# A change to a kernel

A Trainium2 kernel in raw Bass. Each change is traced through the code before it is run; then its result is given, and at the end why.

## The inputs

From the reference program:

~~~python
D_MODEL = 1024
BATCH = 1
SEQ = 128
DEPTH = 2
DEC_BATCH = 1
DEC_SEQ = 256
PAST_LEN = 128
GRID_W = 64
HEAD_DIM = 64
NA_HEADS = 4
NA_WIN_H = 8
NA_WIN_W = 16
MLA_HEADS = 6
MLA_Q_RANK = 256
MLA_KV_RANK = 128
MLA_NOPE_DIM = 64
MLA_ROPE_DIM = 32
MLA_V_DIM = 64
MLA_QK_DIM = MLA_NOPE_DIM + MLA_ROPE_DIM
SWA_HEADS = 6
SWA_KV_HEADS = 2
SWA_WINDOW = 128
ROPE_BASE = 10000.0
Q_BLOCK = 128
N_EXPERTS = 16
N_EXPERT_GROUPS = 4
EXPERTS_PER_GROUP = N_EXPERTS // N_EXPERT_GROUPS
TOP_K = 2
D_EXPERT = 512
RMS_EPS = 1e-6
N_MOD = 6
NA_IN = 3 * NA_HEADS * HEAD_DIM
MLA_IN = MLA_Q_RANK + MLA_KV_RANK + MLA_ROPE_DIM
SWA_IN = (SWA_HEADS + 2 * SWA_KV_HEADS) * HEAD_DIM
IN_WIDTH = NA_IN + MLA_IN + SWA_IN
MIX_WIDTH = NA_HEADS * HEAD_DIM + MLA_HEADS * MLA_V_DIM + SWA_HEADS * HEAD_DIM
kernel_name = "hybrid_prefix_flow_trunk_step"
~~~

The reference program's inputs, by name, type and shape:

~~~text
x_prompt: float32 [1, 128, 1024]
x_sample: float32 [1, 256, 1024]
c: float32 [1, 1024]
cache_na_k: float32 [1, 2, 128, 4, 64]
cache_na_v: float32 [1, 2, 128, 4, 64]
cache_mla_ckv: float32 [1, 2, 128, 128]
cache_mla_kpe: float32 [1, 2, 128, 32]
cache_swa_k: float32 [1, 2, 128, 2, 64]
cache_swa_v: float32 [1, 2, 128, 2, 64]
c_ctx: float32 [1024]
w_ada: float32 [2, 1024, 6144]
b_ada: float32 [2, 6144]
g_attn: float32 [2, 1024]
w_in: float32 [2, 1024, 1824]
g_mla_q: float32 [2, 256]
w_mla_qb: float32 [2, 256, 576]
g_mla_kv: float32 [2, 128]
w_mla_kvb: float32 [2, 128, 768]
na_rpb: float32 [2, 4, 15, 31]
swa_sink: float32 [2, 6]
w_out: float32 [2, 1024, 1024]
g_ffn: float32 [2, 1024]
w_router: float32 [1024, 16]
b_router: float32 [16]
w_gate: float32 [2, 16, 1024, 512]
w_up: float32 [2, 16, 1024, 512]
w_down: float32 [2, 16, 512, 1024]
g_final: float32 [1024]
~~~

## The kernel

This version passes the check below. Parts that the changes do not touch are left out, as marked.

~~~python
from contextlib import ExitStack
import numpy as np
import concourse.bass as bass
from concourse import mybir
F32 = mybir.dt.float32
F32R = mybir.dt.float32r
BF16 = mybir.dt.bfloat16
I32 = mybir.dt.int32
ALU = mybir.AluOpType
ACT = mybir.ActivationFunctionType
AX = mybir.AxisListType
P = 128
D = 1024
KT = D // P
DEPTH = 2
TP = 128
TS = 256
T = TP + TS
NT = T // P
# ... lines 20 to 22 left out
HD = 64
NAH, NWH, NWW = 4, 8, 16
# ... lines 25 to 28 left out
NE, NG, EPG, TOPK = 16, 4, 4, 2
DE = 512
EPS = 1e-6
# ... lines 32 to 45 left out
ADA_FIRST = [(0, c) for c in range(4)]
# ... lines 47 to 66 left out
def constants():
# ... lines 68 to 90 left out
    a = angles(HD)
# ... lines 92 to 96 left out
    put("cosm", np.concatenate([cs, cs]), slice(ND, QKD))
    put("sinm", np.concatenate([-sn, sn]), slice(ND, QKD))
# ... lines 99 to 107 left out
    put("before", np.tile((e[None, :] < e[:, None]).astype(np.float32).reshape(1, 16), (P, 1)))
    put("tokid", i[:, None] + P * np.arange(NT)[None, :] - BIG)
    return c
def ada_jobs(chunks):
    rows, turned = [f"A{x}{c}" for x, c in chunks], [f"B{x}{c}" for x, c in chunks]
    return [rows[0]] + [j for pair in zip(rows[1:] + [None], turned) for j in pair if j]
def ada_in_step(i):
    if i % 3 == 2 or 2 * i // 3 + (i % 3 == 1) > len(ADA_ATT):
        return []
    k = 2 * (i // 3) + i % 3
    return ([f"B{x}{c}" for x, c in ADA_ATT[k - 1:k]] if k else []) + [f"A{x}{c}" for x, c in ADA_ATT[k:k + 1]]
# ... lines 119 to 125 stand in the diff
        n += ["rq0", "rq1", "rq2"] + [f"mv{t}" for t in range(4)] + ["rows1", "rows2"]
        for i in range(NS + LAG_PV):
            if i < NS:
                n.append(f"S{i}")
            if l == 0:
                n += ada_in_step(i)
            if 0 <= i - LAG_T < NS:
# ... lines 133 to 142 stand in the diff
        if wide:
            at += at % 2
        b = at % NB
        taken = [b, b + 1] if wide else [b]
        before = {busy[k] for k in taken if busy[k] is not None}
# ... lines 148 to 157 left out
LAG_PV = 3
PAIRED = {f"{k}{i}" for k in "ST" for i in range(len(STEPS))}
def heads(pair):
    return (("na", (2 * pair, 2 * pair + 1)) if pair < 2 else ("mla", (2 * pair - 4, 2 * pair - 3)) if pair < 5
# ... lines 162 to 167 stand in the diff
            return ctx.enter_context(nc.sbuf_tensor(name, shape, dt))
        def both(name, shape):
            with ExitStack() as first:
                plain = first.enter_context(nc.sbuf_tensor(name, shape, F32))
            return plain, sb(name + "_r", shape, F32R)
        def sem(name):
            return ctx.enter_context(nc.semaphore(name))
        ring, ring_r = zip(*(both(f"ring{i}", [P, CW]) for i in range(SLOTS)))
        cst = sb("cst", [P, KEPT_W])
        zT = sb("zT", [P, KT, T])
        hT = sb("hT", [P, KT, T])
        vT = sb("vT", [P, 2, P])
        modT = sb("modT", [P, DEPTH, 48, 2])
        gain = sb("gain", [P, 2, KT, 2])
        sil = sb("sil", [P, 3, 16])
        sil32 = sb("sil32", [P, KT, 32])
        arow = sb("arow", [P, 512])
        identb = sb("identb", [P, P], BF16)
# ... lines 186 to 192 stand in the diff
        brt = sb("brt", [P, NE])
        cnt = sb("cnt", [P, 4])
        cnti = sb("cnti", [P, 2], I32)
        idxg = sb("idxg", [P, NE + 1], I32)
        idxs = sb("idxs", [P, NE + 1], I32)
        gsl = sb("gsl", [P, NE])
        gcol = sb("gcol", [P, 2])
        wqb = sb("wqb", [P, 2, MH * QKD])
        wkvb = sb("wkvb", [P, MH * (ND + VD)])
# ... lines 202 to 204 left out
        def carve(n, base=None, src=work):
            if base is not None:
# ... lines 207 to 213 left out
        xrows = c3(carve(NT * D, 0), NT)
# ... lines 215 to 218 left out
        vna = c3(carve(4 * NAH * HD), 4)
# ... lines 220 to 224 left out
        swk = carve(TK)
        swv = c3(carve(4 * SKV * HD), 4)
        bm_at = at[0]
        bm = c3(carve(2 * NAH * TS), 2 * NAH)
# ... lines 229 to 234 stand in the diff
        csk = carve(SKV * HD)
        ckp = carve(QKD)
        sqm = c3(carve(3 * T), 3)
        cq = c3(carve(2 * T, pr_at), 2)
# ... lines 239 to 241 left out
        rows_o = hT[:, 6:8, :].rearrange("p a b -> p (a b)")[:, 0:4 * P + RD]
        grow = c3(carve(2 * D, 0), 2)
        xs_hi, xs_lo = (c3(carve(D, src=work_r), KT) for _ in range(2))
        ysb = c3(carve(2 * D), 2)
        sa = carve(DE)
        aT_hi, aT_lo = (c3(carve(DE, src=work_r), 4) for _ in range(2))
# ... lines 248 to 251 left out
        wr32 = c3(carve(KT * 32), KT)
        onehot = carve(2 * NT * EPG * P, 2 * D, work_r).rearrange("p (b t e s) -> p b t e s", b=2, t=NT, e=EPG)
# ... lines 254 to 256 left out
        assert at[0] <= 6 * D
        hrow = [grow[:, 0, :], grow[:, 1, :], carve(D, 6 * D)]
        rlog = carve(T)
        yl = carve(2 * NT * D, yl_at).rearrange("p (t k d) -> p t k d", t=NT, k=2)
# ... lines 261 to 263 left out
        ident, ones = cv("ident"), cv("ones")
        hscr = nc.dram_tensor("hscr", [T, D], F32, kind="Internal").ap()
        yscr = nc.dram_tensor("yscr", [TOPK * T, D], F32, kind="Internal").ap()
        bscr = nc.dram_tensor("bscr", [DEPTH * NAH * DRS, GW * TW], F32, kind="Internal").ap()
# ... lines 268 to 273 stand in the diff
        s_vec = sem("s_vec")
        s_swaf = sem("s_swaf")
        s_x = [sem(f"s_x{i}") for i in range(3)]
        s_chainv = sem("s_chainv")
        s_chaina = sem("s_chaina")
        s_chainp = sem("s_chainp")
        s_silx = sem("s_silx")
# ... lines 281 to 288 stand in the diff
        s_cache = sem("s_cache")
        s_lat = sem("s_lat")
        s_bs = sem("s_bs")
# ... lines 292 to 335 left out
        s_gf = {(l, p): [sem(f"s_g_{l}{p}{i}") for i in range(2)] for l in range(DEPTH) for p in range(1, PASSES)}
        s_scf = {(l, p): [sem(f"s_sc_{l}{p}{i}") for i in range(2)] for l in range(DEPTH) for p in range(1, PASSES)}
# ... lines 338 to 351 left out
        def fill_begin(j):
            for b, n in JOB[j][2]:
                nc.tensor.wait_ge(s_evac[b], n)
            return bank(j)
        def filled(j, ins):
            ins.then_inc(s_fill[JOB[j][0]], 1)
        def is_filled(eng, j):
            eng.wait_ge(s_fill[JOB[j][0]], JOB[j][1] + 1)
        def take(eng, j):
            is_filled(eng, j)
            return bank(j)
        def evac(j, ins):
            ins.then_inc(s_evac[JOB[j][0]], 1)
        def read_out(eng, j):
            eng.wait_ge(s_evac[JOB[j][0]], JOB[j][1] + 1)
        class Chain:
            def __init__(self, eng, s):
                self.eng, self.s, self.n = eng, s, 0
            def __call__(self, ins):
                self.n += 1
                ins.then_inc(self.s, 1)
# ... lines 373 to 382 left out
        def sel(cond):
            return slice(TP, T) if cond == 0 else slice(0, TP)
# ... lines 385 to 415 left out
        def _(sp):
# ... lines 417 to 525 left out
            for t in range(NT):
                read_out(sp, f"fo{t}0")
                read_out(sp, f"fo{t}1")
# ... lines 529 to 531 left out
            sp.wait_ge(s_store, 16 * 6 * DEPTH)
        @block.tensor
        def _(pe):
            mm = nc.tensor.matmul
            turn_ = nc.tensor.transpose
            def turn4(j, src):
                b = fill_begin(j)
# ... lines 539 to 550 stand in the diff
                    for k in range(nk):
# ... lines 552 to 560 stand in the diff
            filled("vecA", turn_(b[:, 0:P], vecs[:, 0, :], ident))
            b = fill_begin("vecB")
            filled("vecB", turn_(b[:, 0:30], vecs[0:30, 1, :], ident[0:30, 0:30]))
            for t in range(NT):
# ... lines 565 to 570 stand in the diff
                    kind, x, c = j[0], int(j[1]), int(j[2:])
                    if kind == "A":
                        w = arrived(pe, l, ("ada", x, c)).rearrange("p (k n) -> p k n", k=KT)
                        b = fill_begin((l, j))
                        for k in range(KT):
                            last = mm(b[32 * (k % 4):32 * (k % 4) + 32, :], sil32[:, k, :], w[:, k, :], start=(k < 4), stop=(k >= 4),
                                      skip_group_check=True)
                    else:
                        read_out(pe, (l, f"A{x}{c}"))
                        b = fill_begin((l, j))
                        for k in range(4):
# ... lines 582 to 590 stand in the diff
                    b = fill_begin((l, name))
# ... lines 592 to 606 stand in the diff
                proj("ckv", w, 0, KR)
                proj("kpe", w, KR - ND, QKD)
                proj("swk", w, KR + RD, P)
                for t in range(NT):
                    proj_rows(f"swv{t}", w, KR + RD + P, P, t)
                w = arrived(pe, l, ("in", 0)).rearrange("p (k n) -> p k n", k=KT)
                pe.wait_ge(s_sqm, 2 * l + 1)
                sums((l, "nqc"), sqm[:, 0:2, :], 2)
                proj("naq0", w, 0, P)
                pe.wait_ge(s_sqm, 2 * l + 2)
                sums((l, "nkc"), sqm[:, 2:3, :], 1)
                proj("naq1", w, P, P)
                spread((l, "nqb"), 4 * l + 2)
                proj("nak0", w, 2 * P, P)
                spread((l, "nkb"), 4 * l + 3)
                proj("nak1", w, 3 * P, P)
                read_out(pe, (l, "swk"))
                b = fill_begin((l, "rk"))
                filled((l, "rk"), mm(b[:, 0:TS], cv("rot"), swk[:, TP:T], start=True, stop=True))
                read_out(pe, (l, "kpe"))
                b = fill_begin((l, "rkp"))
                filled((l, "rkp"), mm(b[0:QKD, 0:TS], cv("rotm")[0:QKD, :], kpeT[0:QKD, TP:T], start=True, stop=True))
                w = arrived(pe, l, ("in", 3))[:, 0:KT * 384].rearrange("p (k n) -> p k n", k=KT)
                for i in range(3):
                    proj(f"swq{i}", w, i * P, P)
                pe.wait_ge(s_lat, 16 * 2 * (l + 1))
                read_out(pe, (l, "nqb"))
                for h in range(MH):
                    b = fill_begin((l, f"mq{h}"))
                    for k in range(2):
                        last = mm(b[0:QKD, 0:T], wqb[:, k, h * QKD:(h + 1) * QKD], cq[:, k, :], start=(k == 0), stop=(k == 1))
                    filled((l, f"mq{h}"), last)
                pe.wait_ge(s_cache, 16 * 6 * (l + 1))
                turn4((l, "cache1"), lambda k: (cnk[:, 0:P], cnk[:, P:2 * P], cck, csk)[k])
                b = fill_begin((l, "cache2"))
# ... lines 642 to 691 left out
                def turn(i):
                    fill_begin((l, f"T{i}"))
                    b = two_banks((l, f"T{i}"), 512)
                    for s in range(2):
                        pe.wait_ge(s_nrm, 2 * (l * NS + i) + s + 1)
                        for c in range(1 if STEPS[i][1] == 0 else 3):
                            last = turn_(b[:, s, c * P:(c + 1) * P], pr[(2 * i + s) % 6][:, c * P:(c + 1) * P], ident)
                    filled((l, f"T{i}"), last)
                def values(i):
                    pair, t = STEPS[i]
                    g, hs = heads(pair)
                    read_out(pe, (l, f"T{i}"))
# ... lines 704 to 706 left out
                    for k, c in enumerate(chunks):
                        for s, h in enumerate(hs):
                            o = bO[i // 3 % 2][64 * s:64 * s + 64, t * P:(t + 1) * P]
                            v = (vna[:, c, h * HD:(h + 1) * HD] if g == "na" else mv[:, c, h * VD:(h + 1) * VD] if g == "mla"
                                 else swv[:, c, s * HD:(s + 1) * HD])
                            last = mm(o, v, pt[i % 2][:, s, k * P:(k + 1) * P], start=(k == 0), stop=(k == len(chunks) - 1))
# ... lines 713 to 722 left out
                pe.wait_ge(s_o, 8 * (l + 1))
                for n in range(KT):
                    if n % 4 == 0:
                        w = arrived(pe, l, ("out", n // 4)).rearrange("p (k n) -> p k n", k=KT)
# ... lines 727 to 743 stand in the diff
                turn4((l, "hr00"), lambda k: hT[:, k, 0:P])
                read_out(pe, (l, "router"))
                b = fill_begin((l, "routerT"))
                for t in range(NT):
                    last = turn_(b[:, t * P:(t + 1) * P], rlog[:, t * P:(t + 1) * P], ident)
                filled((l, "routerT"), last)
                for i in range(1, 2 * NT):
                    t, h = divmod(i, 2)
                    turn4((l, f"hr{t}{h}"), lambda k: hT[:, 4 * h + k, t * P:(t + 1) * P])
# ... lines 753 to 756 left out
                b = fill_begin((l, "rank"))
                for t in range(NT):
                    for t2 in range(t):
                        mm(b[:, t * NE:(t + 1) * NE], ones, m[:, t2, :], start=(t2 == 0), stop=False)
                    mm(b[:, t * NE:(t + 1) * NE], cv("tri"), m[:, t, :], start=(t == 0), stop=True)
                for t in range(NT):
                    last = mm(b[:, 3 * NE:4 * NE], ones, m[:, t, :], start=(t == 0), stop=(t == NT - 1))
                filled((l, "rank"), last)
                for j in route[5:]:
                    ada(j)
                for bk in range(NB):
                    pe.wait_ge(s_evac[bk], sum(JOB[j][0] == bk for j in LIST[:LIST.index((l, "y00"))]))
                def experts(p):
                    n = PASSES * l + p
                    for q in range(NG):
                        pe.wait_ge(s_oneh, n * NG + q + 1)
                        for t in range(NT):
                            for e in range(EPG):
                                c = e * 4
                                last = mm(bS[q][:, c:c + 4], onehot[:, q % 2, t, e, :], vals[:, t, q * EPG + e, :],
# ... lines 777 to 845 left out
                pe.wait_ge(s_as, done * NE)
                pe.wait_ge(s_ys, done * NE)
                for t in range(NT):
# ... lines 849 to 859 stand in the diff
            A_ = nc.scalar.activation
            act.wait_ge(s_silx, 1)
            A_(sil[:, 1, :], sil[:, 0, :], ACT.Exp, scale=-1.0).then_inc(s_silx, 1)
            def copy(j, dst, n, rows=slice(0, P), scale=1.0):
                b = take(act, j)
                src = b[rows, 0:n]
                if len(dst.shape) == 3:
                    src = src.rearrange("p (a b) -> p a b", a=dst.shape[1])
# ... lines 868 to 885 stand in the diff
                    if before >= 0:
                        is_filled(act, (l, "B{}{}".format(*ADA_ALL[before])))
# ... lines 888 to 899 stand in the diff
                for t in range(NT):
                    copy((l, f"nav{t}"), vna[:, t, :], NAH * HD)
                copy((l, "kpe"), kpeT[0:QKD, 0:T], T, rows=slice(0, QKD))
# ... lines 903 to 910 left out
                for h in range(MH):
                    copy((l, f"mq{h}"), mq[0:QKD, h, :], T, rows=slice(0, QKD), scale=MSCALE)
                b = take(act, (l, "cache1"))
                A_(kna[:, :, T:TK], b[:, 0:2 * P].rearrange("p (a b) -> p a b", a=2), ACT.Copy)
                A_(ckvT[:, T:TK], b[:, 2 * P:3 * P], ACT.Copy)
                evac((l, "cache1"), A_(swk[:, T:TK], b[:, 3 * P:4 * P], ACT.Copy))
                copy((l, "cache2"), kpeT[0:QKD, T:TK], P, rows=slice(0, QKD))
                if l == 0:
                    act.wait_ge(s_bscr, 16)
                for qr in range(GR):
                    for h in range(NAH):
                        src = bass.AP(bscr.tensor, ((l * NAH + h) * DRS + GR - 1 - qr) * GW * TW + GW - 1,
                                      [[TW - 1, GW], [GW * TW, GR], [1, GW]])
                        dst = bm[GW * (qr % 2):GW * (qr % 2 + 1), NAH * (qr // 2) + h, :]
                        act.dma_start(dst.rearrange("p (r c) -> p r c", r=GR), src).then_inc(s_bmd, 16)
                for h in range(MH):
                    copy((l, f"mk{h}"), mk[0:ND, h, :], TK, rows=slice(0, ND))
# ... lines 928 to 930 left out
                b = take(act, (l, "rows2"))
                evac((l, "rows2"), A_(rows_o[:, 4 * P:4 * P + RD], b[:, ND:QKD], ACT.Copy))
                def exps(i):
# ... lines 934 to 945 left out
                    take(act, (l, f"S{i}"))
                    b = two_banks((l, f"S{i}"), n)
                    for s in range(2):
                        ins = A_(pr[(2 * i + s) % 6][:, 0:n], b[:, s], ACT.Exp, bias=st[:, r, 0, s:s + 1],
                                 accum_out=st[:, r, 1, s:s + 1])
                    evac((l, f"S{i}"), ins)
                    if pair >= 5:
                        A_(st[:, r, 3, :], st[:, r, 2, :], ACT.Exp).then_inc(s_snk, 1)
                def turned(i):
# ... lines 955 to 957 left out
                    take(act, (l, f"T{i}"))
                    evac((l, f"T{i}"), A_(pt[i % 2][:, :, 0:n], two_banks((l, f"T{i}"), n), ACT.Copy))
                for i in range(NS + LAG_T):
                    for j in ada_in_step(i) if l == 0 else []:
                        ada_row(l, j)
                    if i >= LAG_T:
# ... lines 964 to 971 stand in the diff
                copy((l, "router"), rlog, T)
                read_out(act, (l, "routerT"))
                A_(rw[:, 0, :], rw[:, 0, :], ACT.Exp, scale=-1.0).then_inc(s_rexp, 1)
                for t in range(NT):
                    copy((l, f"hr{t}0"), hrow[t][:, 0:512], 512)
                    copy((l, f"hr{t}1"), hrow[t][:, 512:1024], 512)
                    read_out(act, (l, f"hr{t}1"))
# ... lines 979 to 981 left out
                def experts(p):
                    n = PASSES * l + p
                    def upper(e, kind, slot, i=0, use=0):
# ... lines 985 to 990 left out
                        A_(w_hi[:, slot % 2, :], ring[slot][:], ACT.Copy).then_inc(s_hi, 1)
                    def tokens_upper(e):
                        act.wait_ge(s_xt, n * (NE + 1) + e + 1)
                        wait(act, s_gu, n * NE + e)
                        A_(xs_hi[:, 0:4, :], bX[0][:].rearrange("p (k s) -> p k s", k=4), ACT.Copy)
                        A_(xs_hi[:, 4:8, :], bX[1][:].rearrange("p (k s) -> p k s", k=4), ACT.Copy).then_inc(s_xh, 1)
                    def silu(e):
                        act.wait_ge(s_gd, n * NE + e + 1)
                        wait(act, s_at, n * NE + e)
                        A_(sa, bG[:], ACT.Silu).then_inc(s_sg, 1)
                    def turned_upper(e):
                        act.wait_ge(s_at, n * NE + e + 1)
                        wait(act, s_y, n * NE + e)
                        A_(aT_hi, bA[:].rearrange("p (k s) -> p k s", k=4), ACT.Copy).then_inc(s_ah, 1)
                    def rows_out(e, par, stored):
# ... lines 1006 to 1008 left out
                        A_(ysb[:, par, 512:1024], bY[1][:], ACT.Copy).then_inc(s_ys, 1)
# ... lines 1010 to 1049 left out
                            act.sem_inc(s, k)
                act.wait_ge(s_sc[0], (l + 1) * SC_PASS)
                act.wait_ge(s_sc[1], (l + 1) * SC_PASS)
                act.wait_ge(s_further, (PASSES - 1) * (l + 1))
# ... lines 1054 to 1061 stand in the diff
        def _(v):
            tt, ts, stt, tc = (nc.vector.tensor_tensor, nc.vector.tensor_scalar, nc.vector.scalar_tensor_tensor,
                               nc.vector.tensor_copy)
            chain = Chain(v, s_chainv)
            v.wait_ge(s_const, 16)
            tc(identb[:], ident)
            v.wait_ge(s_swaf, 16)
            tc(swab[:], swaf)
            for name, i, n in (("vecA", 0, P), ("vecB", 1, 30)):
                b = take(v, name)
                evac(name, tc(vT[:, i, 0:n], b[:, 0:n]))
            read_out(v, "vecB")
            tc(sil[:, 0, :], vT[:, 1, 0:16]).then_inc(s_silx, 1)
            v.wait_ge(s_silx, 2)
            chain(ts(sil[:, 2, :], sil[:, 1, :], 1.0, None, ALU.add))
            chain(nc.vector.reciprocal(sil[:, 1, :], sil[:, 2, :]))
            nc.vector.memset(sil32[:, :, 2:32], 0.0)
            tt(sil32[:, :, 0:2].rearrange("p k c -> p c k"), sil[:, 0, :].rearrange("p (c k) -> p c k", c=2),
               sil[:, 1, :].rearrange("p (c k) -> p c k", c=2), ALU.mult).then_inc(s_sil, 1)
            for t in range(NT):
                b = take(v, f"x{t}0")
# ... lines 1083 to 1107 stand in the diff
                    b = take(v, (l, j))
                    mod = modT[:, x, 4 * c:4 * c + 4, :]
                    partial = b[:].rearrange("p (j g r) -> p j r g", j=4, g=4)[:, :, 0:2, :]
                    evac((l, j), nc.vector.tensor_reduce(mod, partial, AX.X, ALU.add))
                    read_out(v, (l, j))
                    tt(mod, mod, vT[:, 0, x * 48 + 4 * c:x * 48 + 4 * c + 4].unsqueeze(2).to_broadcast([P, 4, 2]), ALU.add)\
                        .then_inc(s_mod, 1)
            def gains(l, which):
                a = 96 + 16 * which + l * KT
                g = vT[:, 0, a:a + KT].unsqueeze(2).to_broadcast([P, KT, 2])
                chain(ts(gain[:, which], modT[:, l, 24 * which + 8:24 * which + 16, :], 1.0, None, ALU.add))
# ... lines 1119 to 1144 stand in the diff
                gains(l, 0)
                normalise((l, "n1b"), l, 0)
                for i in range(2):
                    b = take(v, (l, f"cq{i}"))
                    ins = tc(cq[:, i, :], b[:, 0:T])
                    evac((l, f"cq{i}"), ins)
                read_out(v, (l, "cq1"))
                tt(sqm[:, 0:2, :], cq, cq, ALU.mult).then_inc(s_sqm, 1)
                b = take(v, (l, "ckv"))
                evac((l, "ckv"), tc(ckvT[:, 0:T], b[:, 0:T]))
                read_out(v, (l, "ckv"))
                tt(sqm[:, 2, :], ckvT[:, 0:T], ckvT[:, 0:T], ALU.mult).then_inc(s_sqm, 1)
                b = take(v, (l, "swk"))
                evac((l, "swk"), tc(swk[:, 0:T], b[:, 0:T]))
                read_out(v, (l, "swk"))
                rsqrt((l, "nqc"), QR)
                b = take(v, (l, "nqb"))
                for i in range(2):
                    ins = stt(cq[:, i, :], cq[:, i, :], vT[:, 1, 24 + 2 * l + i:25 + 2 * l + i], b[:, 0:T], ALU.mult, ALU.mult)
                evac((l, "nqb"), ins)
                rsqrt((l, "nkc"), KR)
                b = take(v, (l, "nkb"))
                evac((l, "nkb"), stt(ckvT[:, 0:T], ckvT[:, 0:T], vT[:, 1, 28 + l:29 + l], b[:, 0:T], ALU.mult, ALU.mult))
                def rope(j, x, swapped, angles, rows, tmp):
                    b = take(v, j)
                    cs, sn = (cv(a)[rows, :] for a in angles)
                    if len(x.shape) == 3:
                        cs = cs.unsqueeze(1).to_broadcast([cs.shape[0], x.shape[1], TS])
                        sn = sn.unsqueeze(1).to_broadcast([sn.shape[0], x.shape[1], TS])
                    evac(j, tt(tmp, swapped(b), sn, ALU.mult))
                    chain(tt(x, x, cs, ALU.mult))
                    return tt(x, x, tmp, ALU.add)
                full, mr = slice(0, P), slice(ND, QKD)
# ... lines 1178 to 1184 left out
                for i in range(3):
                    ins = rope((l, f"rq{i}"), swq[:, i, TP:T], lambda b: b[:, 0:TS], sw, full, ropet[:, 0, :])
                    if i < 2:
                        chain(ins)
                ins.then_inc(s_qkv, 1)
# ... lines 1190 to 1193 left out
                def top(i):
                    pair, t = STEPS[i]
                    r = i % 4
                    take(v, (l, f"S{i}"))
                    b = two_banks((l, f"S{i}"), P if t == 0 else T)
                    ins = nc.vector.tensor_reduce(st[:, r, 0, :], b, AX.X, ALU.max, negate=True)
                    if pair >= 5:
                        chain(ins)
                        chain(tt(st[:, r, 0, :], st[:, r, 0, :], nsink[:, l, pair - 5, :], ALU.min))
                        ins = tt(st[:, r, 2, :], st[:, r, 0, :], nsink[:, l, pair - 5, :], ALU.subtract)
                    ins.then_inc(s_max, 1)
                def norm(i):
# ... lines 1206 to 1208 left out
                    read_out(v, (l, f"S{i}"))
                    den = st[:, r, 1, :]
                    if pair >= 5:
                        v.wait_ge(s_snk, l * 9 + i - 14)
                        chain(tt(st[:, r, 5, :], den, st[:, r, 3, :], ALU.add))
                        den = st[:, r, 5, :]
                    chain(nc.vector.reciprocal(st[:, r, 4, :], den))
                    for s in range(2):
                        x = pr[(2 * i + s) % 6][:, 0:n]
                        ts(x, x, st[:, r, 4, s:s + 1], None, ALU.mult).then_inc(s_nrm, 1)
                def out(nth):
# ... lines 1220 to 1223 left out
                    tc(hT[:, pair, :], bO[nth % 2][:, 0:T]).then_inc(s_o, 1)
                for i in range(NS + LAG_PV + 1):
                    if i < NS:
                        top(i)
                    if 1 <= i <= NS:
                        norm(i - 1)
                    for j in ada_in_step(i) if l == 0 else []:
# ... lines 1231 to 1247 stand in the diff
                R = [rw[:, i, :] for i in range(12)]
                def g4(x):
                    return x.rearrange("p (g e) -> p g e", e=EPG)
                def te(x):
                    return x.rearrange("p (t e) -> p t e", t=NT)
                def spread4(x, which):
                    y = g4(x)
                    return (y.unsqueeze(2) if which == "i" else y.unsqueeze(3)).to_broadcast([P, y.shape[1], EPG, EPG])
                before = cv("before").rearrange("p (j i) -> p j i", j=EPG)
                def beaten(x, dst, n):
                    c1, c2 = cmp1[:, 0:n], cmp2[:, 0:n]
                    chain(tt(c1, spread4(x, "i"), spread4(x, "j"), ALU.is_equal))
                    chain(tt(c1, c1, before.unsqueeze(1).to_broadcast([P, n, EPG, EPG]), ALU.mult))
                    chain(tt(c2, spread4(x, "i"), spread4(x, "j"), ALU.is_gt))
                    chain(tt(c1, c1, c2, ALU.add))
                    chain(nc.vector.tensor_reduce(g4(dst), c1, AX.X, ALU.add))
                b = take(v, (l, "routerT"))
                evac((l, "routerT"), nc.vector.tensor_reduce(
                    te(R[0]), b[:, 0:T].rearrange("p (t g r) -> p t r g", t=NT, g=4)[:, :, 0:NE, :], AX.X, ALU.add))
                v.wait_ge(s_rexp, l + 1)
                chain(ts(R[1], R[0], 1.0, None, ALU.add))
                chain(nc.vector.reciprocal(R[2], R[1]))
                chain(tt(te(R[3]), te(R[2]), brt[:].unsqueeze(1).to_broadcast([P, NT, NE]), ALU.add))
                beaten(R[3], R[5], NT * NG)
                chain(ts(R[5], R[5], TOPK - 0.5, None, ALU.is_lt))
                chain(tt(R[6], R[3], R[5], ALU.mult))
                chain(nc.vector.tensor_reduce(R[7][:, 0:NT * NG], g4(R[6]), AX.X, ALU.add))
                beaten(R[7][:, 0:NT * NG], R[8][:, 0:NT * NG], NT)
                chain(ts(R[8][:, 0:NT * NG], R[8][:, 0:NT * NG], 0.5, None, ALU.is_lt))
                tt(g4(R[4]), g4(R[5]), R[8][:, 0:NT * NG].unsqueeze(2).to_broadcast([P, NT * NG, EPG]), ALU.mult)\
# ... lines 1278 to 1281 left out
                chain(tt(R[6], R[2], R[4], ALU.mult))
# ... lines 1283 to 1302 left out
                def experts(p):
                    n = PASSES * l + p
                    if p:
                        ts(rank, rank, -float(P), None, ALU.add).then_inc(s_rest, 1)
# ... lines 1307 to 1312 left out
                    def slots(q):
# ... lines 1314 to 1318 left out
                        nc.vector.tensor_reduce(gsl[:, c], sl[:, :, 2:4], AX.X, ALU.add).then_inc(s_slot, 1)
                    for q in range(NG):
                        if q >= 2:
                            slots(q - 2)
                        for t in range(NT):
                            ins = tt(onehot[:, q % 2, t], cv("iota").unsqueeze(1).to_broadcast([P, EPG, P]),
                                     rk[:, t, q * EPG:(q + 1) * EPG].unsqueeze(2).to_broadcast([P, EPG, P]), ALU.is_equal)
                        ins.then_inc(s_oneh, 1)
# ... lines 1327 to 1329 left out
                    def rest(e, kind, slot):
                        m = chunk_no(l, p, e, kind)
                        v.wait_ge(s_hi, m + 1)
                        tt(ring_r[slot][:], ring[slot][:], w_hi[:, slot % 2, :].bitcast(F32), ALU.subtract).then_inc(s_lo, 1)
                    def tokens_rest(e):
                        v.wait_ge(s_xh, n * (NE + 1) + e + 1)
                        for h in range(2):
                            ins = tt(xs_lo[:, 4 * h:4 * h + 4, :], bX[h][:].rearrange("p (k s) -> p k s", k=4),
                                     xs_hi[:, 4 * h:4 * h + 4, :].bitcast(F32), ALU.subtract)
                        ins.then_inc(s_xs, 1)
                    def activate(e, par):
# ... lines 1341 to 1344 left out
                        stt(sa, bU[:], gcol[:, par:par + 1], sa, ALU.mult, ALU.mult).then_inc(s_a, 1)
                    def turned_rest(e):
                        v.wait_ge(s_ah, n * NE + e + 1)
                        tt(aT_lo, bA[:].rearrange("p (k s) -> p k s", k=4), aT_hi.bitcast(F32), ALU.subtract).then_inc(s_as, 1)
# ... lines 1349 to 1384 left out
                def add_rows(t):
                    v.wait_ge(s_yl[t], 16 * TOPK * (l + 1))
                    tt(yl[:, t, 0, :], yl[:, t, 0, :], yl[:, t, 1, :], ALU.add).then_inc(s_ysum, 1)
                add_rows(0)
                for t in range(NT):
                    if t + 1 < NT:
                        add_rows(t + 1)
                    cond = 1 if t == 0 else 0
                    for h in range(2):
                        b = take(v, (l, f"y{t}{h}"))
                        for k in range(4):
                            x = zT[:, 4 * h + k, t * P:(t + 1) * P]
# ... lines 1397 to 1405 stand in the diff
        @block.gpsimd
        def _(g):
            g.dma_start(swaf, C_dram[:, KEPT_W:CONST_W]).then_inc(s_swaf, 16)
# ... lines 1409 to 1412 left out
            for l in range(DEPTH):
                g.dma_start(sinks[:, l, :], A["swa_sink"][l:l + 1, :].to_broadcast([P, SH])).then_inc(s_bs, 16)
            g.dma_start(brt[:], A["b_router"].rearrange("(o e) -> o e", o=1).to_broadcast([P, NE])).then_inc(s_bs, 16)
            g.dma_start(wr[:], A["w_router"].rearrange("(k p) e -> p k e", p=P)).then_inc(s_bs, 16)
            for i in range(DEPTH * NAH):
                g.dma_start(bpad[DRS * i:DRS * (i + 1), GW - NWW:GW + NWW - 1],
                            A["na_rpb"][i // NAH, i % NAH, NWH - GR:NWH + GR - 1, :]).then_inc(s_bp, 16)
            g.wait_ge(s_bp, 16 * DEPTH * NAH)
            nrow = DEPTH * NAH * DRS
            g.dma_start(bscr.rearrange("r (q c) -> r q c", q=GW), bpad[0:nrow, :].unsqueeze(1).to_broadcast([nrow, GW, TW]))\
                .then_inc(s_bscr, 16)
            for l in range(DEPTH):
                is_filled(g, "x21" if l == 0 else (l - 1, "y21"))
                if l == 0:
                    read_out(g, "vecB")
# ... lines 1428 to 1436 left out
                read_out(g, (l, "cache2"))
                nc.gpsimd.tensor_copy(mk[ND:QKD, :, :], kpeT[ND:QKD, :].unsqueeze(1).to_broadcast([RD, MH, TK])).then_inc(s_kpr, 1)
                read_out(g, (l, "rows2"))
# ... lines 1440 to 1446 left out
                g.wait_ge(s_bmd, 16 * GR * NAH * (l + 1))
# ... lines 1448 to 1505 left out
~~~

## The check

Each version is built for the chip and then run in the instruction-level simulator with its race detector on. The run must end, and the outputs must be finite and agree with the reference within bounds. A version can fail by a data race, a semaphore race, a deadlock, NaN or inf, wrong values, a read of memory that it has not written, or a refusal by the build. The simulator fills memory that was never written with NaN and refuses most reads of bytes that still belong to an earlier tile.

## Change 1, to the kernel above

~~~diff
--- before.py
+++ after.py
@@ -119,7 +119,7 @@
 def job_order():
     order = ["vecA", "vecB"] + [f"x{t}{h}" for t in range(NT) for h in range(2)]
     for l in range(DEPTH):
-        n = ["n1c"] + (ada_jobs(ADA_FIRST) if l == 0 else []) + ["n1b"]
+        n = (ada_jobs(ADA_FIRST) if l == 0 else []) + ["n1b"]
         n += ["cq0", "cq1"] + [f"nav{t}" for t in range(NT)] + ["ckv", "kpe", "swk"] + [f"swv{t}" for t in range(NT)]
         n += ["nqc", "naq0", "nkc", "naq1", "nqb", "nak0", "nkb", "nak1", "rk", "rkp", "swq0", "swq1", "swq2"]
         n += [f"mq{h}" for h in range(MH)] + ["cache1", "cache2", "rm0", "rm1", "rm2"] + [f"mk{h}" for h in range(MH)]
@@ -133,10 +133,10 @@
                 n.append(f"T{i - LAG_T}")
         n += [f"op{k}" for k in range(KT)]
         r = ada_jobs(ADA_ROUTE) if l == 0 else []
-        n += r[0:1] + ["n2c"] + r[1:3] + ["n2b", "router", "hr00", "routerT"] + [f"hr{t}{h}" for t in range(NT) for h in range(2)][1:]
+        n += r[0:3] + ["n2b", "router", "hr00", "routerT"] + [f"hr{t}{h}" for t in range(NT) for h in range(2)][1:]
         n += r[3:5] + ["rank"] + r[5:] + [f"y{t}{h}" for t in range(NT) for h in range(2)]
         order += [(l, j) for j in n]
-    order += ["nfc", "nfb"] + [f"fo{t}{h}" for t in range(NT) for h in range(2)]
+    order += ["nfb"] + [f"fo{t}{h}" for h in range(2) for t in range(NT)]
     at, signalled, busy, where = 0, [0] * NB, [None] * NB, {}
     for j in order:
         wide = j[1] in PAIRED if type(j) is tuple else False
@@ -162,6 +162,13 @@
             else ("swa", (pair - 5, pair - 2)))
 JOB = job_order()
 LIST = list(JOB)
+PIECES = 2 * NT
+def norm_no(l, which):
+    return 2 * l + which
+def squares_before(l, which):
+    return (PIECES + KT) * l + PIECES * which
+def roots_before(l, which):
+    return 4 * l + 3 * which
 def build(nc, A, C_dram, O):
     with ExitStack() as ctx:
         def sb(name, shape, dt=F32):
@@ -186,7 +193,6 @@
         swab = sb("swab", [P, 2 * TS], BF16)
         sinks = sb("sinks", [P, DEPTH, SH])
         ns = sb("ns", [P, 6, NT])
-        diag = sb("diag", [P, NT, P])
         st = sb("st", [P, 4, 6, 2])
         nsink = sb("nsink", [P, DEPTH, 3, 2])
         wr = sb("wr", [P, KT, NE])
@@ -229,6 +235,7 @@
         pr_at = at[0]
         pr5 = c3(carve(5 * T), 5)
         pr = [pr5[:, 0], pr5[:, 1], pr5[:, 2], pr5[:, 3], pr5[:, 4], kpeT[:, 0:T]]
+        sq_sum, sq_new = pr5[:, 0], [pr5[:, 1], pr5[:, 2]]
         pt = [c3(wqb[:].rearrange("p k n -> p (k n)")[:, 0:2 * T], 2), c3(wkvb[:, 0:2 * T], 2)]
         cnk = carve(NAH * HD, bm_at)
         cck = carve(KR)
@@ -268,6 +275,7 @@
         every_bank = ctx.enter_context(nc.psum_tensor("bank", [P, 8, 512], F32))
         banks = [every_bank[:, b, :] for b in range(8)]
         bO = banks[6:8]
+        bN = banks[7]
         bX, bG, bU, bA, bY = banks[0:2], banks[2], banks[3], banks[4], banks[5:7]
         bS = (bA, bG, bU, bY[0])
         s_const = sem("s_const")
@@ -281,8 +289,9 @@
         s_sil = sem("s_sil")
         s_mod = sem("s_mod")
         s_sq = sem("s_sq")
-        s_part = sem("s_part")
-        s_diag = sem("s_diag")
+        s_sqadd = sem("s_sqadd")
+        s_sum = sem("s_sum")
+        s_root = sem("s_root")
         s_xn = sem("s_xn")
         s_hv = sem("s_hv")
         s_ha = sem("s_ha")
@@ -539,12 +548,19 @@
                 for k in range(4):
                     last = turn_(b[:, k * P:(k + 1) * P], src(k), ident)
                 filled(j, last)
-            def partition_sums(j, n):
-                pe.wait_ge(s_part, n)
-                b = fill_begin(j)
+            def piece_sums(l, t, h):
+                pe.wait_ge(s_sq, squares_before(l, 0) + 2 * t + h + 1)
+                for k in range(4 * h, 4 * h + 4):
+                    last = mm(bN[:, t:t + 1], hT[:, k, t * P:(t + 1) * P], ones[:, 0:1], start=(k == 0), stop=(k == KT - 1))
+                if (t, h) == (NT - 1, 1):
+                    last.then_inc(s_sum, 1)
+            def sums_of_added(l):
+                pe.wait_ge(s_sqadd, (KT - 1) * (l + 1))
                 for t in range(NT):
-                    last = mm(b[:, t:t + 1], diag[:, t, :], ones[:, 0:1], start=True, stop=True)
-                filled(j, last)
+                    last = mm(bN[:, t:t + 1], sq_sum[:, t * P:(t + 1) * P], ones[:, 0:1], start=True, stop=True)
+                last.then_inc(s_sum, 1)
+            def h_ready(l, which, k):
+                pe.wait_ge((s_ha, s_hv)[k % 2], 4 * norm_no(l, which) + k // 2 + 1)
             def sums(j, sq, nk):
                 b = fill_begin(j)
                 for t in range(NT):
@@ -552,9 +568,11 @@
                         last = mm(b[:, t:t + 1], sq[:, k, t * P:(t + 1) * P], ones[:, 0:1], start=(k == 0), stop=(k == nk - 1))
                 filled(j, last)
             def spread(j, n):
-                pe.wait_ge(s_diag, n)
+                pe.wait_ge(s_root, n)
                 b = fill_begin(j)
-                filled(j, mm(b[:, 0:T], ones, diag[:].rearrange("p t q -> p (t q)"), start=True, stop=True))
+                for t in range(NT):
+                    last = mm(b[:, t * P:(t + 1) * P], ns[:, 1, t:t + 1].to_broadcast([P, P]), ident, start=True, stop=True)
+                filled(j, last)
             pe.wait_ge(s_const, 16)
             pe.wait_ge(s_vec, 16 * 8)
             b = fill_begin("vecA")
@@ -565,6 +583,9 @@
                 pe.wait_ge(s_x[t], 16)
                 for h in range(2):
                     turn4(f"x{t}{h}", lambda k: xrows[:, t, (4 * h + k) * P:(4 * h + k + 1) * P])
+            for t in range(NT):
+                for h in range(2):
+                    piece_sums(0, t, h)
             pe.wait_ge(s_sil, 1)
             for l in range(DEPTH):
                 def ada(j):
@@ -582,9 +603,11 @@
                             last = turn_(b[:, k * P:(k + 1) * P], arow[:, k * P:(k + 1) * P], ident)
                     filled((l, j), last)
                 route = ada_jobs(ADA_ROUTE) if l == 0 else []
-                def proj(name, w, c, m):
+                def proj(name, w, c, m, first_after=None):
                     b = fill_begin((l, name))
                     for k in range(KT):
+                        if first_after is not None:
+                            h_ready(l, first_after, k)
                         last = mm(b[0:m, 0:T], w[:, k, c:c + m], hT[:, k, :], start=(k == 0), stop=(k == KT - 1))
                     filled((l, name), last)
                 def proj_rows(name, w, c, m, t):
@@ -592,15 +615,12 @@
                     for k in range(KT):
                         last = mm(b[:, 0:m], hT[:, k, t * P:(t + 1) * P], w[:, k, c:c + m], start=(k == 0), stop=(k == KT - 1))
                     filled((l, name), last)
-                partition_sums((l, "n1c"), 2 * l + 1)
                 for j in ada_jobs(ADA_FIRST) if l == 0 else []:
                     ada(j)
-                spread((l, "n1b"), 4 * l + 1)
-                pe.wait_ge(s_hv, 2 * l + 1)
-                pe.wait_ge(s_ha, 2 * l + 1)
+                spread((l, "n1b"), roots_before(l, 0) + 1)
                 w = arrived(pe, l, ("in", 1)).rearrange("p (k n) -> p k n", k=KT)
                 for i in range(2):
-                    proj(f"cq{i}", w, NAH * HD + i * P, P)
+                    proj(f"cq{i}", w, NAH * HD + i * P, P, 0 if i == 0 else None)
                 for t in range(NT):
                     proj_rows(f"nav{t}", w, 0, NAH * HD, t)
                 w = arrived(pe, l, ("in", 2))[:, 0:KT * 416].rearrange("p (k n) -> p k n", k=KT)
@@ -727,17 +747,16 @@
                     proj(f"op{n}", w, (n % 4) * P, P)
                 for j in route[0:1]:
                     ada(j)
-                partition_sums((l, "n2c"), 2 * l + 2)
+                sums_of_added(l)
                 for j in route[1:3]:
                     ada(j)
-                spread((l, "n2b"), 4 * l + 4)
-                pe.wait_ge(s_hv, 2 * l + 2)
-                pe.wait_ge(s_ha, 2 * l + 2)
+                spread((l, "n2b"), roots_before(l, 1) + 1)
                 if l == 0:
                     pe.wait_ge(s_bs, 16 * 4)
                 pe.wait_ge(s_wr, 2 * (l + 1))
                 b = fill_begin((l, "router"))
                 for k in range(KT):
+                    h_ready(l, 1, k)
                     last = mm(b[32 * (k % 4):32 * (k % 4) + 32, 0:T], wr32[:, k, :], hT[:, k, :], start=(k < 4), stop=(k >= 4),
                               skip_group_check=True)
                 filled((l, "router"), last)
@@ -849,11 +868,15 @@
                     pe.wait_ge(s_ysum, l * NT + t + 1)
                     for h in range(2):
                         turn4((l, f"y{t}{h}"), lambda k: yl[:, t, 0, (4 * h + k) * P:(4 * h + k + 1) * P])
-            partition_sums("nfc", 2 * DEPTH + 1)
-            spread("nfb", 4 * DEPTH + 1)
-            pe.wait_ge(s_hv, 2 * DEPTH + 1)
-            for t in range(NT):
+                    if t:
+                        for h in range(2):
+                            piece_sums(l + 1, t - 1, h)
                 for h in range(2):
+                    piece_sums(l + 1, NT - 1, h)
+            spread("nfb", roots_before(DEPTH, 0) + 1)
+            for h in range(2):
+                pe.wait_ge(s_hv, 4 * norm_no(DEPTH, 0) + h + 1)
+                for t in range(NT):
                     turn4(f"fo{t}{h}", lambda k: hT[:, 4 * h + k, t * P:(t + 1) * P])
         @block.scalar
         def _(act):
@@ -868,18 +891,26 @@
                 evac(j, A_(dst, src, ACT.Copy, scale=scale))
             for t in range(NT):
                 copy(f"x{t}1", zT[:, 4:8, t * P:(t + 1) * P], 512)
-            def squares():
-                for k in range(0, KT, 4):
-                    last = A_(hT[:, k:k + 4, :], zT[:, k:k + 4, :], ACT.Square)
-                last.then_inc(s_sq, 1)
+            def piece_squares(written):
+                for t in range(NT):
+                    for h in range(2):
+                        read_out(act, written(t, h))
+                        x = slice(4 * h, 4 * h + 4), slice(t * P, (t + 1) * P)
+                        A_(hT[:, x[0], x[1]], zT[:, x[0], x[1]], ACT.Square).then_inc(s_sq, 1)
+            def squares_behind_out(l):
+                for n in range(KT):
+                    read_out(act, (l, f"op{n}"))
+                    if n >= 3:
+                        act.wait_ge(s_sqadd, (KT - 1) * l + n - 2)
+                    A_(sq_new[n % 2] if n else sq_sum, zT[:, n, :], ACT.Square).then_inc(s_sq, 1)
             def modulate(l, which):
-                act.wait_ge(s_xn, 2 * l + which + 1)
-                for k in range(4):
+                for k in range(0, KT, 2):
+                    act.wait_ge(s_xn, 4 * norm_no(l, which) + k // 2 + 1)
                     for cond in range(2):
                         x = hT[:, k, sel(cond)]
                         last = A_(x, x, ACT.Identity, bias=modT[:, l, 24 * which + k, cond:cond + 1],
                                   scale=gain[:, which, k, cond:cond + 1])
-                last.then_inc(s_ha, 1)
+                    last.then_inc(s_ha, 1)
             def ada_row(l, j):
                 if j[0] == "A":
                     before = ADA_ALL.index((int(j[1]), int(j[2:]))) - 1
@@ -888,12 +919,7 @@
                     copy((l, j), arow[:], 512)
             for l in range(DEPTH):
                 route = ada_jobs(ADA_ROUTE) if l == 0 else []
-                if l == 0:
-                    read_out(act, "x20")
-                    read_out(act, "x21")
-                else:
-                    read_out(act, (l - 1, "y21"))
-                squares()
+                piece_squares(lambda t, h: f"x{t}{h}" if l == 0 else (l - 1, f"y{t}{h}"))
                 for j in ada_jobs(ADA_FIRST) if l == 0 else []:
                     ada_row(l, j)
                 modulate(l, 0)
@@ -964,8 +990,7 @@
                         turned(i - LAG_T)
                     if i < NS:
                         exps(i)
-                read_out(act, (l, "op7"))
-                squares()
+                squares_behind_out(l)
                 for j in route[0:3]:
                     ada_row(l, j)
                 modulate(l, 1)
@@ -1054,8 +1079,7 @@
                 for t in range(NT):
                     for k in range(TOPK):
                         act.dma_start(yl[:, t, k, :], yscr[k * T + t * P:k * T + (t + 1) * P, :]).then_inc(s_yl[t], 16)
-            read_out(act, (DEPTH - 1, "y21"))
-            squares()
+            piece_squares(lambda t, h: (DEPTH - 1, f"y{t}{h}"))
             for t in range(NT):
                 copy(f"fo{t}0", xrows[:, t, 0:512], 512)
         @block.vector
@@ -1083,25 +1107,29 @@
                 evac(f"x{t}0", tc(zT[:, 0:4, t * P:(t + 1) * P], b[:].rearrange("p (a b) -> p a b", a=4)))
             read_out(v, "x20")
             read_out(v, "x21")
-            def feature_sums(n):
-                v.wait_ge(s_sq, n)
-                nc.vector.tensor_reduce(diag[:].rearrange("p t q -> p (t q)"), hT[:].rearrange("p k t -> p t k"), AX.X, ALU.add)\
-                    .then_inc(s_part, 1)
             def rsqrt(j, nfeat):
-                b = take(v, j)
+                if j in JOB:
+                    b = take(v, j)
+                else:
+                    v.wait_ge(s_sum, norm_no(*j) + 1)
+                    b = bN
                 x, y, t1, t2, xh = ns[:, 0, :], ns[:, 1, :], ns[:, 2, :], ns[:, 3, :], ns[:, 5, :]
-                evac(j, ts(x, b[:, 0:NT], 1.0 / nfeat, EPS, ALU.mult, ALU.add))
-                read_out(v, j)
+                ins = ts(x, b[:, 0:NT], 1.0 / nfeat, EPS, ALU.mult, ALU.add)
+                if j in JOB:
+                    evac(j, ins)
+                    read_out(v, j)
+                else:
+                    chain(ins)
                 chain(ts(ns[:, 4, :].bitcast(I32), x.bitcast(I32), 1, None, ALU.logical_shift_right))
                 ts(xh, x, -0.5, None, ALU.mult)
                 chain(ts(y.bitcast(I32), ns[:, 4, :].bitcast(I32), -1.0, 1597463007.0, ALU.mult, ALU.add))
-                for _ in range(3):
+                for i in range(3):
                     chain(tt(t1, y, y, ALU.mult))
                     chain(tt(t2, t1, xh, ALU.mult))
-                    chain(stt(y, t2, 1.5, y, ALU.add, ALU.mult))
-                for t in range(NT):
-                    ins = ts(diag[:, t, :], ident, y[:, t:t + 1], None, ALU.mult)
-                ins.then_inc(s_diag, 1)
+                    ins = stt(y, t2, 1.5, y, ALU.add, ALU.mult)
+                    if i < 2:
+                        chain(ins)
+                ins.then_inc(s_root, 1)
             def ada(l, j):
                 if j[0] == "B":
                     x, c = int(j[1]), int(j[2:])
@@ -1119,26 +1147,33 @@
                 chain(tt(gain[:, which], gain[:, which], g, ALU.mult))
             def normalise(j, l, which):
                 b = take(v, j)
-                half = b[:, 0:T].unsqueeze(1).to_broadcast([P, 4, T])
-                ins = tt(hT[:, 0:4, :], zT[:, 0:4, :], half, ALU.mult)
-                if l is not None:
-                    ins.then_inc(s_xn, 1)
-                evac(j, tt(hT[:, 4:8, :], zT[:, 4:8, :], half, ALU.mult))
-                read_out(v, j)
-                if l is None:
-                    for k in range(KT):
-                        ins = ts(hT[:, k, :], hT[:, k, :], vT[:, 1, 16 + k:17 + k], None, ALU.mult)
-                else:
-                    for k in range(4, KT):
-                        for cond in range(2):
-                            x = hT[:, k, sel(cond)]
-                            ins = ts(x, x, gain[:, which, k, cond:cond + 1], modT[:, l, 24 * which + k, cond:cond + 1],
-                                     ALU.mult, ALU.add)
+                def modulate(k):
+                    for cond in range(2):
+                        x = hT[:, k, sel(cond)]
+                        ins = ts(x, x, gain[:, which, k, cond:cond + 1], modT[:, l, 24 * which + k, cond:cond + 1],
+                                 ALU.mult, ALU.add)
+                    ins.then_inc(s_hv, 1)
+                for k in range(KT):
+                    ins = tt(hT[:, k, :], zT[:, k, :], b[:, 0:T], ALU.mult)
+                    if k == KT - 1:
+                        evac(j, ins)
+                        read_out(v, j)
+                    elif k % 2 == 0:
+                        ins.then_inc(s_xn, 1)
+                    else:
+                        chain(ins)
+                    if k % 2:
+                        modulate(k)
+            def normalise_last(j):
+                b = take(v, j)
+                for k in range(KT):
+                    ins = stt(hT[:, k, :], zT[:, k, :], vT[:, 1, 16 + k:17 + k], b[:, 0:T], ALU.mult, ALU.mult)
+                    if k == KT // 2 - 1:
+                        ins.then_inc(s_hv, 1)
                 ins.then_inc(s_hv, 1)
             for l in range(DEPTH):
                 route = ada_jobs(ADA_ROUTE) if l == 0 else []
-                feature_sums(2 * l + 1)
-                rsqrt((l, "n1c"), D)
+                rsqrt((l, 0), D)
                 for j in ada_jobs(ADA_FIRST) if l == 0 else []:
                     ada(l, j)
                 v.wait_ge(s_mod, len(ADA_FIRST if l == 0 else ADA_ALL))
@@ -1231,17 +1266,24 @@
                         ada(l, j)
                     if i >= LAG_PV + 1 and (i - LAG_PV - 1) % 3 == 2:
                         out((i - LAG_PV - 1) // 3)
+                def add_squares(n):
+                    v.wait_ge(s_sq, squares_before(l, 1) + n + 1)
+                    if n > 1:
+                        v.wait_ge(s_sqadd, (KT - 1) * l + n - 1)
+                    tt(sq_sum, sq_sum, sq_new[n % 2], ALU.add).then_inc(s_sqadd, 1)
                 for n in range(KT):
                     b = take(v, (l, f"op{n}"))
                     for cond in range(2):
                         x = zT[:, n, sel(cond)]
                         ins = stt(x, b[:, sel(cond)], modT[:, l, 16 + n, cond:cond + 1], x, ALU.mult, ALU.add)
                     evac((l, f"op{n}"), ins)
+                    if n > 1:
+                        add_squares(n - 1)
                 read_out(v, (l, "op7"))
                 v.wait_ge(s_mod, len(ADA_FIRST) + N_ADA - 4)
                 gains(l, 1)
-                feature_sums(2 * l + 2)
-                rsqrt((l, "n2c"), D)
+                add_squares(KT - 1)
+                rsqrt((l, 1), D)
                 for j in route[0:3]:
                     ada(l, j)
                 normalise((l, "n2b"), l, 1)
@@ -1397,9 +1439,8 @@
                             ins = stt(x, b[:, k * P:(k + 1) * P], modT[:, l, 40 + 4 * h + k, cond:cond + 1], x, ALU.mult, ALU.add)
                         evac((l, f"y{t}{h}"), ins)
                 read_out(v, (l, "y21"))
-            feature_sums(2 * DEPTH + 1)
-            rsqrt("nfc", D)
-            normalise("nfb", None, 0)
+            rsqrt((DEPTH, 0), D)
+            normalise_last("nfb")
             for t in range(NT):
                 b = take(v, f"fo{t}1")
                 evac(f"fo{t}1", tc(xrows[:, t, 512:1024], b[:]))
~~~

### Trace

1. Hunks in order:
 - `job_order` drops `n1c`, `n2c`, `nfc` and lists the `fo` jobs h-outer.
 - Helpers: `PIECES` = 6, `norm_no`, `squares_before`, `roots_before`.
 - `diag` goes. `sq_sum`, `sq_new` alias `pr5[:,0..2]`. `bN` = bank 7. Semaphores `s_sqadd`, `s_sum`, `s_root` replace `s_part`, `s_diag`.
 - PE: `piece_sums`, `sums_of_added`, `h_ready`; `spread` reads `ns[:,1]` broadcast; `proj` and the router wait per k; the final sums and `fo` loop change.
 - ACT: `piece_squares`, `squares_behind_out`, pairwise `modulate`.
 - DVE: `rsqrt` on `bN` or a job, `normalise` per k, new `normalise_last`, `add_squares`.

2. Counts of `s_sq`. ACT adds 6 in `piece_squares` and 8 in `squares_behind_out`, so 14 per layer. The layer-0 pieces are 1..6 and PE waits 2t+h+1, last 6. The op squares are 7..14, and `add_squares(n)` waits 6+n+1: n=1 waits 8, which is squares 0 and 1; n=7 waits 14. Layer 1 starts at `squares_before(1,0)` = 14. The final pieces are 29..34 against 28+1..28+6. All agree.

3. `s_sum`, `s_root`, `s_xn`, `s_ha`, `s_hv`. `s_sum` gets one increment per norm and DVE waits `norm_no+1`: 1, 2, 3, 4, 5. `s_root` per layer is (l,0), nqc, nkc, (l,1), that is 4l+1..4l+4, and the spreads wait on just those values; the last waits 9. `s_xn` rises at even k (four per norm). `s_hv` rises at odd k, `s_ha` at even k in ACT. `h_ready` at k=7 waits `s_hv` 4n+4, which is met. The final half-way and end increments bring `s_hv` to 17 and 18, matching 16+h+1.

4. Can `sq_new` be overwritten while still being added? ACT at n=3 writes `sq_new[1]`, last read by add 1, and waits `s_sqadd` 7l+1. At n=7 it waits 7l+5, add 5, the same parity. `add_squares(n)` waits for its own previous add. DVE runs add n-1 after op n, while ACT's square n-1 needs only op n-1 evacuated. No cycle arises here.

5. Does `pr5` still have readers at op time? PE's transposes of `pr` precede op0 on the PE, and ACT's first square has `read_out(act, (l, "op0"))`, which depends on that matmul having filled. What lies in the same work bytes in the router phase (the place of `wr32`) depends on left-out carve lines, so nothing is concluded about it.

6. Bank 7. Does `bN` collide with `bO[1]`? `sums_of_added` follows `pe.wait_ge(s_o, 8 * (l + 1))`, so DVE has read the attention output out. `piece_sums` of the next layer comes after the experts, which use banks 0..6. DVE's read of `bN` precedes its `s_root` increment, and PE's later bank-7 writes come after a spread that waits on it.

7. Accumulation in `bN`. Each column t runs k=0..7 before column t+1 opens, in both the initial loop and the `t - 1` loop. The Trainium skill's PSUM page says a first matmul clears bits of the whole bank, not data; a finished column keeps its sum. Closed by the order of the t loop.

8. `spread`: `ns[:, 1, t:t+1].to_broadcast([P, P])` as stationary against `ident` gives out[p,q] = y[q], which is the wanted row. Is `ns` rewritten while PE reads it? After each `rsqrt`, DVE takes the spread job (`n1b`, `nqb`, `nkb`, `n2b`) before the next `rsqrt`, so the reads are complete.

9. hT in `piece_squares`. ACT writes after `read_out` of y{t}{h}, so zT there is done. PE's earlier hT readers (`hr` transposes) are well before. DVE's `normalise` overwrites hT after taking `n1b`, which PE issues after the sums. Ordered.

10. Evacuations of the new DVE functions. `normalise` still has `evac(j, ins)` at k=7. `normalise_last("nfb")` does `b = take(v, j)`, runs eight `stt` reads of `b[:, 0:T]`, and increments only `s_hv`, twice. No `evac("nfb", ...)` appears. The old `normalise` gave `evac(j, ...)` for `nfb` too. Does anyone need that increment?

11. After `nfb` the list has fo00, fo10, fo20, fo01, fo11, fo21, six narrow jobs (`wide` is only for tuples). If `nfb` is at position m, fo21 is at m+6. `b = at % NB`, with the definition of NB left out. It is bounded by printed lines: wide jobs take `[b, b + 1]` after only `at += at % 2`, so NB must be even; `bO` = banks 6 and 7 accumulates across S and T jobs that rotate over the pool, with no job waits, so NB is at most 6. With NB = 6, fo21 lands on the bank of `nfb`; with 4, fo01 does.

12. What does fo21 wait for? `turn4` calls `fill_begin`, which does `nc.tensor.wait_ge(s_evac[b], n)` for each pair in `JOB[j][2]`, formed from `before`, the previous occupant(s) of the bank. `read_out` shows job number i on a bank is complete at i+1, so the pair for fo21 demands the increment belonging to `nfb`. Lines 148 to 157 are left out, but `fill_begin` and `read_out` fix this meaning.

13. Could another increment stand in? After `nfb` the sole remaining job on that bank is fo21 itself, whose evacuation follows its fill. The other `fo` evacuations raise other banks' semaphores. So the count stays one short. PE stops at `turn4("fo21")`, DVE stops at `take(v, "fo21")`, and SP stops at `read_out(sp, "fo21")`. Nothing breaks the circle.

14. Weighing. Counts, bank 7 and the square buffers close on printed lines. The lost evacuation of `nfb` is met on every schedule, at the last transpose before the output rows. The expected end is a hang after nearly the whole kernel has run, with the unseen `wr32` placement as the only rival that could speak earlier.

Verdict before the run: it deadlocks (chance of passing: 4 in 100).

### Result

The version deadlocked.

~~~text
DeadlockException: Deadlock detected!
simulate(): machine quiescent with 14 timeline(s) still parked — deadlock:
  Core 0: DVE waits for PE, PE waits for DVE.
  The program has branches, so an instruction said to be still to come may never run.
  Core 0: DVE is stuck at I-11920 (TensorCopy, kernel.py:1446): s_fill0 (Sem199) is 68 and must be >= 69. PE I-7206 (Matmult, kernel.py:549) would add 1, but comes 3 instructions after I-7203, where PE is stuck.
  Core 0: PE is stuck at I-7203 (Matmult, kernel.py:549): s_evac0 (Sem205) is 67 and must be >= 68. DVE I-11920 (TensorCopy, kernel.py:1446) would add 1, but DVE is stuck at it.
  Core 0: ACT is stuck at I-12566 (EventSemaphore, just after kernel.py:891): barrier_Pool_Activation_PE_DVE_SP_release (Sem97) is 0 and must be >= 1. PL I-12575 (EventSemaphore) would add 4, but comes 1 instruction after I-12574, where PL is stuck.
  Core 0: SP is stuck at I-657 (DMACopy, kernel.py:539): s_evac0 (Sem205) is 67 and must be >= 69. DVE I-11920
~~~

## Trying a fix

Steps 10 to 13 found it: `s_evac0` at 67, with PE needing 68, lacks the increment of `nfb`; DVE's `s_fill0` at 68 instead of 69 is the unfilled `fo21`. The last `stt` should evacuate `nfb`, and PE's second half can wait on that.

~~~diff
--- before.py
+++ after.py
@@ -876,5 +876,8 @@
             spread("nfb", roots_before(DEPTH, 0) + 1)
             for h in range(2):
-                pe.wait_ge(s_hv, 4 * norm_no(DEPTH, 0) + h + 1)
+                if h:
+                    read_out(pe, "nfb")
+                else:
+                    pe.wait_ge(s_hv, 4 * norm_no(DEPTH, 0) + 1)
                 for t in range(NT):
                     turn4(f"fo{t}{h}", lambda k: hT[:, 4 * h + k, t * P:(t + 1) * P])
@@ -1171,5 +1174,5 @@
                     if k == KT // 2 - 1:
                         ins.then_inc(s_hv, 1)
-                ins.then_inc(s_hv, 1)
+                evac(j, ins)
             for l in range(DEPTH):
                 route = ada_jobs(ADA_ROUTE) if l == 0 else []
~~~

The last `stt` now raises `s_evac0` to 68, so `fo21` can begin and its evacuation reaches 69. PE still waits for `s_hv` 17 before the first half and now for `nfb` before the second, so `hT` is ordered and no instruction carries two increments. Nearly all else had already run. The remaining risk is the output comparison, which the deadlock hid. Chance of passing: 91 in 100.

The patched version passed the check.

The pass confirms the cause and shows no second fault behind it. The patch cures: `nfb` gets its missing evacuation, and PE's second half waits on the same last `stt` as before, so no order is added and no overlap is given up; only the 18th `s_hv` increment goes. The message names no `fo` job, so `fo21` is likely, by step 11's bound on the unprinted `NB`. The patched version was not run on a chip.

## Why change 1 failed

The code's own job rule decides: `fill_begin` waits for the evacuation of the bank's previous occupant, so every job that has a successor on its bank must be evacuated. Before the change the old `normalise` did it for `nfb` too, by `evac(j, tt(hT[:, 4:8, :], ...))`.

A chip would stop too: the waits are real semaphore waits, and the Trainium skill's page on debugging hangs names unsatisfiable waits as a cause. Not run there.

The trace in hindsight. The forecast was right. Step 10 decided it, by finding no `evac("nfb", ...)`, and steps 12 and 13 carried it to the circle. Step 4 has a false clause, though its conclusion holds: it says that ACT's square needs "only" its op evacuated, but from n = 3 on square n also waits on `s_sqadd`, for add n-2, which DVE runs after op n-1, so there is still no cycle. Step 11 rested on the unprinted value of `NB`, and step 12 on left-out lines of `job_order`. The deadlock showed that earlier phases do not stop the run first; the patched version, which keeps those lines and passed, also settles for the simulator the doubt of step 5 about the bytes near `wr32`.

To carry over. When a routine that consumes a PSUM job is split or rewritten, check that each new branch still raises the evacuation count for its job, and follow the bank's rotation to the next job that waits for it, even where the job is near the end of the list.
